# A change to a kernel

A Trainium2 kernel in raw Bass. Each change is traced through the code before it is run; then its result is given, and at the end why.

## The inputs

From the reference program:

~~~python
D_MODEL = 2048
BATCH = 1
SEQ = 512
DEPTH = 2
DEC_BATCH = 8
DEC_SEQ = 4
PAST_LEN = 2048
PAGE_SIZE = 128
N_A_LAYERS = DEPTH // 2
N_B_LAYERS = DEPTH - N_A_LAYERS
CONV_WIDTH = 3
CONV_DIM = D_MODEL
N_HEADS = 8
HEAD_DIM = D_MODEL // (2 * N_HEADS)
V_DIM = 2 * HEAD_DIM
QK_DIM = N_HEADS * 2 * HEAD_DIM
ATTN_DIM = N_HEADS * V_DIM
ROT_DIM = HEAD_DIM // 4
ROPE_THETA = 500000.0
Q_BLOCK = 128
EPS = 1e-6
LAMBDA_INITS = tuple(0.8 - 0.6 * math.exp(-0.3 * (N_A_LAYERS + j)) for j in range(N_B_LAYERS))
kernel_name = 'yoco_shortconv_diffattn_step'
_drawn_inputs = setup_inputs
def setup_inputs(seed: int = 0) -> dict:
    key = jax.random.key(seed)
    ks = jax.random.split(key, 20)
    f32 = jnp.float32
    n_pages = PAST_LEN // PAGE_SIZE
    n_used = DEC_BATCH * n_pages
    n_phys = n_used + max(1, n_used // 4)
    def nrm(k, shape, scale):
        return jax.random.normal(k, shape, f32) * scale
    def gain(k, shape):
        return 1.0 + 0.02 * jax.random.normal(k, shape, f32)
    page_table = jax.random.permutation(ks[0], n_phys)[:n_used].reshape(DEC_BATCH, n_pages).astype(jnp.int32)
    return {
        'x_prompt': nrm(ks[1], (BATCH, SEQ, D_MODEL), 1.0),
        'x_sample': nrm(ks[2], (DEC_BATCH, DEC_SEQ, D_MODEL), 1.0),
        'state_conv': nrm(ks[3], (N_A_LAYERS, DEC_BATCH, CONV_WIDTH - 1, CONV_DIM), 1.0),
        'cache_k': nrm(ks[4], (n_phys, PAGE_SIZE, N_HEADS, 2, HEAD_DIM), 1.0),
        'cache_v': nrm(ks[5], (n_phys, PAGE_SIZE, N_HEADS, V_DIM), 1.0),
        'page_table': page_table,
        'norm_a': gain(ks[6], (N_A_LAYERS, D_MODEL)),
        'w_in_a': nrm(ks[7], (N_A_LAYERS, D_MODEL, 4 * CONV_DIM), D_MODEL ** -0.5),
        'conv_w': nrm(ks[8], (N_A_LAYERS, CONV_WIDTH, CONV_DIM), CONV_WIDTH ** -0.5),
        'w_out_a': nrm(ks[9], (N_A_LAYERS, CONV_DIM, D_MODEL), CONV_DIM ** -0.5),
        'norm_kv': gain(ks[10], (D_MODEL,)),
        'w_kv': nrm(ks[11], (D_MODEL, QK_DIM + ATTN_DIM), D_MODEL ** -0.5),
        'k_norm': gain(ks[12], (HEAD_DIM,)),
        'norm_b': gain(ks[13], (N_B_LAYERS, D_MODEL)),
        'w_in_b': nrm(ks[14], (N_B_LAYERS, D_MODEL, QK_DIM + ATTN_DIM), D_MODEL ** -0.5),
        'q_norm': gain(ks[15], (N_B_LAYERS, HEAD_DIM)),
        'lam': nrm(ks[16], (N_B_LAYERS, 4, HEAD_DIM), 0.1),
        'subln_w': gain(ks[17], (N_B_LAYERS, V_DIM)),
        'w_out_b': nrm(ks[18], (N_B_LAYERS, ATTN_DIM, D_MODEL), ATTN_DIM ** -0.5),
    }
def setup_inputs(seed=0):
    import zlib
    import numpy as np
    out = dict(_drawn_inputs(seed))
    spreads = {}
    factors = {'norm_kv': 2.833, 'k_norm': 3.044, 'norm_b': 5.992, 'q_norm': 8.0, 'subln_w': 8.0}
    for name, (base, spread) in spreads.items():
        noise = np.random.default_rng([zlib.crc32(name.encode()), seed]).standard_normal(out[name].shape)
        drawn = base * np.exp(spread * noise) if base else spread * noise
        out[name] = __import__('jax').numpy.asarray(drawn.astype(out[name].dtype))
    for name, factor in factors.items():
        out[name] = (out[name] * factor).astype(out[name].dtype)
    return out
~~~

## The kernel

This version passes the check below. Parts that the changes do not touch are left out, as marked.

~~~python
import math
from contextlib import ExitStack
import concourse.bass as bass
from concourse import mybir
F32 = mybir.dt.float32
F32R = mybir.dt.float32r
I32 = mybir.dt.int32
ALU = mybir.AluOpType
ACT = mybir.ActivationFunctionType
AX = mybir.AxisListType
ds = bass.ds
P = 128
D = 2048
KT = D // P
SEQ = 512
NSEQ, NEW = 8, 4
CONV = 3
H = 8
HC = 2 * H
HD = 128
VD = 256
PAGE = 128
NPG = 16
# ... lines 24 to 26 left out
GS = NSEQ * NEW // G
GT = GP + GS
T = G * GT
TT = SEQ // P
# ... lines 31 to 34 left out
SCALE = HD ** -0.5
# ... lines 36 to 38 left out
SLOTS = 2
class Bag:
    pass
class Chain:
    def __init__(self, eng, sem, base=0):
        self.eng, self.sem, self.base, self.n = eng, sem, base, 0
    def link(self, ins):
        ins.then_inc(self.sem, 1)
        self.n += 1
        self.eng.wait_ge(self.sem, self.base + self.n)
def after(eng, sem, n):
    if n > 0:
        eng.wait_ge(sem, n)
# ... lines 52 to 74 left out
def rsqrt(act, step, at, total, n, m, out, out_squared=None):
    act.activation(out, total, ACT.Ln, bias=m.EPSC[0:total.shape[0], 0:1], scale=1.0 / n).then_inc(step, 1)
    act.wait_ge(step, at + 1)
    if out_squared is not None:
        act.activation(out_squared, out, ACT.Exp, scale=-1.0).then_inc(step, 1)
    return act.activation(out, out, ACT.Exp, scale=-0.5).then_inc(step, 1)
def pair_memory(nc, m, ctx):
    m.WH = [ctx.enter_context(nc.sbuf_tensor(f"w_hi{s}", [P, D], F32R)) for s in range(SLOTS)]
    with nc.sbuf_tensor("w_raw", [P, 2 * SLOTS * D], F32) as raw:
# ... lines 84 to 94 left out
    def sb(name, shape, dt=F32):
        return ctx.enter_context(nc.sbuf_tensor(name, shape, dt))
# ... lines 97 to 102 left out
    m.NLAM = sb("neg_lambda", [P, 1])
    m.GSUB = sb("subln_gain", [P, 2])
    m.WORK = sb("work", [P, 6 * T])
    m.PAGES = sb("page_ids", [1, NSEQ * NPG], I32)
    m.PS = ctx.enter_context(nc.psum_tensor("psum", [P, 8, 512], F32))
    return m
def read_inputs(nc, m, d, st, following, block):
    with ExitStack() as ctx:
        def sb(name, shape, dt=F32):
            return ctx.enter_context(nc.sbuf_tensor(name, shape, dt))
# ... lines 113 to 142 left out
        def _(pool):
# ... lines 144 to 152 left out
            for k in range(0, KT, 2):
                if k == KT // 2:
                    pool.wait_ge(par_ready, 1)
                    pool.wait_ge(raw_in[0], 16)
                    pool.tensor_tensor(tiles(m.RAW[0][:, :]), tiles(m.RAW[0][:, :]),
                                       m.PAR[:, GA:GA + KT].unsqueeze(2).to_broadcast([P, KT, P]), ALU.mult).then_inc(scaled, 1)
# ... lines 159 to 162 left out
        def _(act):
# ... lines 164 to 172 left out
            for at, src, n in rows:
                act.dma_start(prow[at:at + n, :], src).then_inc(par_in, 16)
            act.dma_start(srow[:, :], d["state_conv"].rearrange("l b i c -> (l b i) c")).then_inc(par_in, 16)
            for k in range(KT):
# ... lines 177 to 179 left out
                act.activation(grouped(m.XH[:, k * T:(k + 1) * T]), xt, ACT.Copy).then_inc(xh_ready, 1)
                if k >= 2:
                    act.wait_ge((sq_used, sq_used_odd)[k % 2], k // 2)
                act.activation(grouped(sq[k % 2][:, :]), xt, ACT.Square).then_inc(sq_ready, 1)
                if k == 12:
                    act.wait_ge(scaled, 1)
                    act.activation(m.WH[0][:, :], m.RAW[0][:, :], ACT.Copy).then_inc(hi_ready, 1)
            act.wait_ge(par_t, 3)
            act.activation(lexp[:, :], m.PS[:, 6, 256:258], ACT.Exp).then_inc(lam_exp, 1)
# ... lines 189 to 193 left out
        def _(dve):
            dve.sem_inc(lo_ready, SLOTS)
            for k in range(KT):
# ... lines 197 to 199 left out
                dve.tensor_tensor(grouped(m.XL[:, xk]), m.PS[:, b:b + 2, 0:GT], grouped(m.XH[:, xk].bitcast(F32)),
                                  ALU.subtract).then_inc(xl_ready, 1)
# ... lines 202 to 210 left out
                if k == 6:
                    dve.wait_ge(par_ready, 1)
                    dve.tensor_tensor(lprod[:, :], m.PAR[:, LAM:LAM + 4:2], m.PAR[:, LAM + 1:LAM + 4:2],
                                      ALU.mult).then_inc(lam_ready, 1)
                    dve.tensor_scalar(m.GSUB[:, :], m.PAR[:, SUB:SUB + 2], 1.0 - LAM_INIT, None, ALU.mult).then_inc(dve_step, 1)
# ... lines 216 to 219 left out
            dve.tensor_tensor(m.WL[0][:, :], m.RAW[0][:, :], m.WH[0][:, :].bitcast(F32), ALU.subtract).then_inc(lo_ready, 1)
            dve.wait_ge(lam_exp, 1)
            dve.scalar_tensor_tensor(out=m.NLAM[:, :], in0=lexp[:, 1:2], scalar=-LAM_INIT, in1=lexp[:, 0:1],
                                     op0=ALU.add, op1=ALU.subtract).then_inc(dve_step, 1)
# ... lines 224 to 262 left out
def conv_in(nc, m, d, st, following, one, block):
    cols = CONV_IN_COLS
    NB = 4 * KT
    with ExitStack() as ctx:
        def sb(name, shape, dt=F32):
            return ctx.enter_context(nc.sbuf_tensor(name, shape, dt))
# ... lines 269 to 271 left out
        at = T + KT * GS
# ... lines 273 to 283 left out
        e_ready, yh_ready, yl_ready = sem("a_e_ready"), sem("a_yh_ready"), sem("a_yl_ready")
        lu_ready, lu_turned, lr_ready, lr_out = sem("a_lu_ready"), sem("a_lu_turned"), sem("a_lr_ready"), sem("a_lr_out")
        dve_step, granted = sem("a_dve_step"), m.granted
        one.yl_ready, one.block_done, one.evacuated, one.NB = yl_ready, block_done, evacuated, NB
# ... lines 288 to 303 left out
        def _(pool):
            def scale(j, p):
                pool.wait_ge(raw_in[p % 2], j * 32 + 16 * (p // 2 + 1))
                pool.tensor_tensor(tiles(raw[p % 2][:, :]), tiles(raw[p % 2][:, :]),
                                   m.PAR[:, GA:GA + KT].unsqueeze(2).to_broadcast([P, KT, P]),
                                   ALU.mult).then_inc(scaled, 1)
# ... lines 310 to 315 left out
        def _(act):
            def split_hi(j, p):
                if isinstance(j, int) and j * 4 + p == NB:
                    act.wait_ge(raw_in[0], 16 * (NB // 2 + 1))
                else:
                    act.wait_ge(scaled, j * 4 + (p + 1))
                act.wait_ge(block_done, j * 4 + (p + 1))
                act.activation(m.WH[p % 2][:, :], raw[p % 2][:, :], ACT.Copy).then_inc(hi_ready, 1)
            def body(j):
# ... lines 325 to 330 left out
                act.activation(ex[:, :], zs[:, :], ACT.Exp, scale=-1.0).then_inc(e_ready, 1)
                act.wait_ge(lu_turned, j + 2)
                act.activation(lastr[:, :], m.PS[0:18, 6, 0:P], ACT.Copy).then_inc(lr_ready, 1)
# ... lines 334 to 340 left out
                act.activation(st.YH[:, ds(j * T, T)], zs[:, :], ACT.Copy).then_inc(yh_ready, 1)
# ... lines 342 to 348 left out
        def _(dve):
            dve.sem_inc(evacuated, SLOTS)
            dve.sem_inc(yl_ready, 1)
# ... lines 352 to 354 left out
            def split_lo(j, p):
                dve.wait_ge(hi_ready, j * 4 + (p + 1))
                dve.wait_ge(block_done, j * 4 + (p + 1))
                dve.tensor_tensor(m.WL[p % 2][:, :], raw[p % 2][:, :], m.WH[p % 2][:, :].bitcast(F32),
                                  ALU.subtract).then_inc(lo_ready, 1)
            def body(j):
# ... lines 361 to 365 left out
                dve.tensor_tensor(grouped(cg[:, :]), psum[0][:, :, 0:GT], grouped(st.RS2[:, :]), ALU.mult).then_inc(evacuated, 1)
# ... lines 367 to 372 left out
                for g in range(G):
                    ins = dve.tensor_tensor(us[:, 4 * g:4 * g + 4, 2:6],
# ... lines 375 to 399 left out
                dve.wait_ge(yl_ready, j + 1)
                dve.tensor_tensor(grouped(zs[:, :]), psum[0][:, :, 0:GT], grouped(m.RS[:, :]), ALU.mult).then_inc(evacuated, 1)
# ... lines 402 to 410 left out
                dve.tensor_tensor(grouped(zs[:, :]), psum[1][:, :, 0:GT], grouped(cg[:, :]), ALU.mult).then_inc(evacuated, 1)
                dve.wait_ge(yh_ready, j + 1)
                dve.tensor_tensor(st.YL[:, ds(j * T, T)], zs[:, :], st.YH[:, ds(j * T, T)].bitcast(F32),
                                  ALU.subtract).then_inc(yl_ready, 1)
# ... lines 415 to 440 left out
def conv_out(nc, m, d, st, following, one, block):
    with ExitStack() as ctx:
        def sb(name, shape, dt=F32):
            return ctx.enter_context(nc.sbuf_tensor(name, shape, dt))
# ... lines 445 to 471 left out
        def _(pool):
            pool.wait_ge(one.yl_ready, KT + 1)
# ... lines 474 to 482 left out
            pool.tensor_tensor(tiles(raw[0][:, :]), tiles(raw[0][:, :]),
                               m.PAR[:, gain:gain + KT].unsqueeze(2).to_broadcast([P, KT, P]), ALU.mult).then_inc(scaled, 1)
# ... lines 485 to 487 left out
        def _(act):
            def split_hi(j, s):
                if isinstance(j, int) and j + s == KT:
                    act.wait_ge(scaled, 1)
                else:
                    act.wait_ge(raw_in[s % 2], j * 8 + 16 * (s // 2 + 1))
                act.wait_ge(block_done, j + (s + 1))
                act.activation(m.WH[s % 2][:, :], raw[s % 2][:, :], ACT.Copy).then_inc(hi_ready, 1)
            def body(j):
                for s in range(2):
                    split_hi(j, s + 1)
                    act.wait_ge(x1_ready, j + (s + 1))
                    act.activation(m.XH[:, ds((j + s) * T, T)], x1[s][:, :], ACT.Copy).then_inc(xh_ready, 1)
# ... lines 501 to 503 left out
                    act.activation(sq[:, :], x1[s][:, :], ACT.Square).then_inc(sq_ready, 1)
# ... lines 505 to 517 left out
        def _(dve):
            dve.sem_inc(lo_ready, SLOTS + 1)
            dve.sem_inc(x1_split, 1)
            def split_lo(j, s):
                dve.wait_ge(hi_ready, j + (s + 1))
                dve.wait_ge(block_done, j + (s + 1))
                dve.tensor_tensor(m.WL[s % 2][:, :], raw[s % 2][:, :], m.WH[s % 2][:, :].bitcast(F32),
                                  ALU.subtract).then_inc(lo_ready, 1)
            def body(j):
                for s in range(2):
# ... lines 528 to 538 left out
                    dve.tensor_tensor(m.XL[:, xj], x1[s][:, :], m.XH[:, xj].bitcast(F32), ALU.subtract).then_inc(x1_split, 1)
# ... lines 540 to 543 left out
        def _(pe):
            pe.sem_inc(block_done, SLOTS)
            def column(j, s, wait):
# ... lines 547 to 550 left out
                else:
                    pe.wait_ge(one.evacuated, one.NB + SLOTS - 1 + s)
                    waits = {0: (one.yl_ready, KT), KT - 1: (one.yl_ready, KT + 1)}
# ... lines 554 to 581 left out
FIRST_UNIT_STEP = KT + 2
# ... lines 583 to 588 left out
def units_of(n):
    at = n - FIRST_UNIT_STEP
    if not 0 <= at < len(UNITS_IN_STEP):
        return {}
    first, many = sum(UNITS_IN_STEP[:at]), UNITS_IN_STEP[at]
# ... lines 594 to 596 left out
def moves_in(half):
# ... lines 598 to 601 left out
    return n + (units_of(n).get("A") != unit)
class Softmax:
    def __init__(self, nc, m, d, st):
        def sem(name):
            return new_sem(nc, m, name)
        def work(n, rows=P):
            self.at += n
            return m.WORK[0:rows, self.at - n:self.at]
        self.m, self.d, self.st, self.at = m, d, st, 0
        self.pr, self.prn = work(NPG * HQ), work(NSEQ * HQ, NT)
        self.wt = [work(NPG * WQ) for f in range(2)]
        self.mx, self.den, self.inv, self.mdiag = work(HQ), work(HQ), work(HQ), work(HQ, HQ)
# ... lines 614 to 620 stand in the diff
        self.new_scored, self.new_masked = sem("new_scored"), sem("new_masked")
        self.max_ready, self.max_turned, self.diag_ready = sem("max_ready"), sem("max_turned"), sem("diag_ready")
        self.max_spread, self.shifted, self.exp_ready = sem("max_spread"), sem("shifted"), sem("exp_ready")
# ... lines 624 to 628 left out
    def part(self, f):
        return self.pr[:, f * 512:(f + 1) * 512].rearrange("p (g x) -> p g x", g=NPG)
    def new_of(self, i):
        return self.prn[:, i * HQ:(i + 1) * HQ]
    def masks(self, pool):
# ... lines 634 to 640 left out
        pool.affine_select(out=by_seq, in_=by_seq, compare_op=ALU.is_ge, fill=BIG, base=0,
                           pattern=[[NEW, NSEQ], [1, NEW]], channel_multiplier=-1).then_inc(self.const_step, 1)
# ... lines 643 to 645 left out
        pool.affine_select(out=by_seq, in_=by_seq, compare_op=ALU.is_ge, fill=BIG, base=0,
                           pattern=[[-NEW, NSEQ], [0, NEW]], channel_multiplier=1).then_inc(self.const_ready, 1)
# ... lines 648 to 652 left out
    def exp(self, act, i):
        act.wait_ge(self.shifted, i * 2 + 2)
        act.activation(self.pr, self.pr, ACT.Exp, scale=SCALE).then_inc(self.exp_ready, 1)
        act.activation(self.new_of(i), self.new_of(i), ACT.Exp, scale=SCALE).then_inc(self.exp_ready, 1)
    def group_new(self, act, i):
# ... lines 658 to 661 left out
        for c in range(4):
            at = slice(c * 2 * NEW, (c + 1) * 2 * NEW)
# ... lines 664 to 674 left out
    def max(self, dve, i):
        dve.wait_ge(self.probs_in, 16 * (i + 1))
        dve.tensor_reduce(self.mx.rearrange("p (f x) -> p f x", f=2),
                          self.pr.rearrange("p (f g x) -> p f x g", f=2, g=NPG), AX.X, ALU.max).then_inc(self.max_ready, 1)
    def diag(self, dve, i):
        dve.wait_ge(self.max_turned, i + 1)
        self.chain.link(dve.tensor_reduce(self.mc, self.turned_max, AX.X, ALU.max))
        dve.tensor_scalar(self.mdiag, self.m.IDENT[0:HQ, 0:HQ], self.mc, None, ALU.mult).then_inc(self.diag_ready, 1)
    def shift(self, dve, i):
        dve.wait_ge(self.max_spread, i + 1)
        top = self.spread
        for f in range(2):
            ins = dve.tensor_tensor(self.part(f), self.part(f), top[:, f * WQ:(f + 1) * WQ].unsqueeze(1).to_broadcast([P, NPG, WQ]),
                                    ALU.subtract)
        ins.then_inc(self.shifted, 1)
        dve.tensor_tensor(self.new_of(i), self.new_of(i), top[0:NT, :], ALU.subtract).then_inc(self.shifted, 1)
    def sum(self, dve, i):
        dve.wait_ge(self.exp_ready, i * 2 + 2)
        dve.tensor_reduce(self.den.rearrange("p (f x) -> p f x", f=2),
                          self.pr.rearrange("p (f g x) -> p f x g", f=2, g=NPG), AX.X, ALU.add).then_inc(self.den_ready, 1)
    def weights(self, dve, i):
# ... lines 696 to 698 left out
        inv, link = self.inv, self.chain.link
# ... lines 700 to 724 left out
    def spread_max(self, pe, i):
        pe.wait_ge(self.diag_ready, i + 1)
        pe.matmul(self.spread, self.m.ONES[0:HQ, :], self.mdiag, start=True, stop=True, skip_group_check=True).then_inc(self.max_spread, 1)
    def sum_probs(self, pe, i):
        pe.wait_ge(self.den_ready, i + 1)
        pe.matmul(self.sums, self.m.ONES[:, :], self.den, start=True, stop=False, skip_group_check=True)
        pe.matmul(self.sums, self.m.ONES[0:NT, :], self.new_of(i), start=False, stop=True,
                  skip_group_check=True).then_inc(self.den_sum, 1)
def project_and_score(nc, m, d, st, soft, one, block):
    N = len(KINDS) * KT
    two = Bag()
    with ExitStack() as ctx:
        def sb(name, shape, dt=F32):
            return ctx.enter_context(nc.sbuf_tensor(f"h_{name}", shape, dt))
# ... lines 739 to 844 left out
        def _(act):
# ... lines 846 to 863 left out
            def split_hi(n):
                after(act, block_done, n - 1)
                if n == 1:
                    act.wait_ge(one.o_block_done, KT + SLOTS)
                act.wait_ge(scaled, n // 2 + 1)
                src = tiles(m.RAW[1]) if n == 1 else columns(m.PAIR_RAW, n)
                act.activation(tiles(m.WH[n % 2][:, :]), src, ACT.Copy).then_inc(hi_ready, 1)
            def store(n):
# ... lines 872 to 876 left out
                if turns(n):
# ... lines 878 to 885 left out
                    act.activation(rp, m.PS[:, ROWS, :], ACT.Copy).then_inc(rows_ready, 1)
                    act.activation(rs, m.PS[0:GS, SROWS, 0:G * P], ACT.Copy).then_inc(rows_ready, 1)
                    act.wait_ge(rows_ready, turns_before(n) * 2 + 2)
                    act.dma_start(out_p[kind][:, :, local * P:(local + 1) * P],
                                  rp.rearrange("p (t c) -> p t c", t=TT)).then_inc(out, 16)
                    act.dma_start(out_s[kind][:, :, local * P:(local + 1) * P],
                                  rs.rearrange("p (g c) -> p g c", g=G)).then_inc(out, 16)
            def square(n):
# ... lines 894 to 898 left out
                if normed(n):
                    act.activation(r[s][:, :], plain[s][:, :], ACT.Square).then_inc(sq_ready, 1)
                else:
                    act.activation(r[s][:, :], plain[s][:, :], ACT.Exp, scale=-1.0).then_inc(r_step, 2)
# ... lines 903 to 965 left out
        def _(dve):
            chain = Chain(dve, dve_step)
            soft.chain = Chain(dve, soft.dve_soft)
            def split_lo(n):
                dve.wait_ge(hi_ready, n)
                src = tiles(m.RAW[1]) if n == 1 else columns(m.PAIR_RAW, n)
                dve.tensor_tensor(columns(m.PAIR_LO, n), src, tiles(m.WH[n % 2][:, :].bitcast(F32)), ALU.subtract).then_inc(lo_ready, 1)
            def evacuate(n):
                s = n % 2
                dve.wait_ge(block_done, n + 1)
                if kind_of(n) == "v":
                    after(dve, turned, turns_before(n - 1))
                    after(dve, scratch_out[s], 16 * kept_in_slot(n))
                    dve.tensor_tensor(grouped(tile[s][:, :]), psum[s][:, :, 0:GT], grouped(m.RS[:, :]), ALU.mult).then_inc(evacuated, 1)
                else:
                    dve.tensor_tensor(grouped(plain[s][:, :]), psum[s][:, :, 0:GT], grouped(m.RS[:, :]), ALU.mult).then_inc(evacuated, 1)
# ... lines 982 to 1170 left out
def attend_and_project(nc, m, d, st, soft, one, two, block):
    NR = 5
    NV = NSEQ * NPG
    B = 32
# ... lines 1175 to 1180 stand in the diff
    STARTS = [FIRST + sum(BPS[:n]) for n in range(DONE + 1)]
    assert STARTS[DONE] == NV and DONE + 4 == NP and sum(map(sum, TILES_AFTER.values())) == KT
    with ExitStack() as ctx:
        def sb(name, shape, dt=F32):
            return ctx.enter_context(nc.sbuf_tensor(name, shape, dt))
# ... lines 1186 to 1196 stand in the diff
            pass
        lo1 = sb("wo_lo1", [P, 2 * D], F32R)
        after_heads = sb("after_heads", [P, 3 * 1024])
        pp = [sb("prompt_probs0", [P, 1024])[:, :]]
        ring = [sb(f"ring{s}", [P, D]) for s in range(NR)]
        with nc.sbuf_tensor("wo_raw0", [P, 2 * D], F32) as raw0:
            pass
# ... lines 1204 to 1209 stand in the diff
        zh = heads[:, 6 * 1024:7 * 1024]
        xr = [after_heads[:, s * SEQ:(s + 1) * SEQ] for s in range(2)]
        x2 = [after_heads[:, 1024 + s * SEQ:1024 + (s + 1) * SEQ] for s in range(2)]
        rows = after_heads[:, 2048:2048 + SEQ]
        raw, lo = [raw0[:, :], raw1[:, :]], [lo0[:, :], lo1[:, :]]
        pr, wt, wtn4 = soft.pr, soft.wt, soft.wtn4
        pages, pmx, pden, pinv, mask_diag = m.PAGES, soft.pmx, soft.pden, soft.pinv, soft.mask_diag
# ... lines 1217 to 1224 left out
        osb_ready, o_turned, out_taken = sem("osb_ready"), sem("o_turned"), sem("out_taken")
        inner_in, gate_in = [sem(f"head_in{f}") for f in range(2)], sem("gate_in")
        prompt_scored, prompt_maxed, prompt_exp, prompt_w = (sem("prompt_scored"), sem("prompt_maxed"), sem("prompt_exp"),
                                                             sem("prompt_w"))
        prompt_turned, prompt_wt, o_done, o_taken = sem("prompt_turned"), sem("prompt_wt"), sem("o_done"), sem("o_taken")
        osq_ready, osq_sum, o_ln, normed, y_ready, yh_ready, yl_ready = (sem("osq_ready"), sem("osq_sum"), sem("o_ln"), sem("normed"),
                                                                         sem("y_ready"), sem("yh_ready"), sem("yl_ready"))
        dve_prompt, dve_tail = sem("b_dve_prompt"), sem("b_dve_tail")
# ... lines 1233 to 1240 stand in the diff
            eng.wait_ge(page_in[n % NR], 16 * (n // NR + 1))
        def weights_at(p, c):
            return (c // 2 * NPG + p) * (WQ // 2) + c % 2 * 2 * NEW
        def columns(bufs, n):
            return tiles(bufs[n // 2 % 2])[:, :, n % 2 * P:(n % 2 + 1) * P]
        def place(v):
            if v < FIRST:
# ... lines 1248 to 1253 stand in the diff
            cache_v = d["cache_v"].rearrange("n p h e -> n p (h e)")
            wout = d["w_out_b"][0]
            def load_pair(p):
                if p == 0:
                    sp.wait_ge(two.unit_scored, UNITS)
                    sp.wait_ge(two.half_out, 32 * NSEQ)
                    sp.wait_ge(two.last_out, 64)
                elif p == 1:
                    sp.wait_ge(prompt_scored, H * TT)
# ... lines 1263 to 1268 left out
            def load_x(n):
                if n < 2:
                    sp.wait_ge(prompt_scored, H * TT)
# ... lines 1272 to 1288 left out
            for n in range(NV + KT):
                load_page(n)
                if n == FIRST - 4 * NR:
                    load_pair(0)
                if n == FIRST + 1:
# ... lines 1294 to 1301 left out
                        load_x(x)
        @block.gpsimd
        def _(pool):
# ... lines 1305 to 1317 stand in the diff
            for c in range(4):
                pool.dma_start(vnew[c * B:(c + 1) * B, :],
                               d["new_v_sample"].rearrange("b t h e -> (b t) (h e)")[:, c * 512:(c + 1) * 512]).then_inc(vnew_in, 16)
# ... lines 1321 to 1324 left out
        def _(act):
            out_p = d["y_prompt"].rearrange("o (t p) c -> p (o t) c", p=P)
            out_s = d["y_sample"].rearrange("b t c -> (b t) c")
            def take_rows(i):
                act.wait_ge(out_done, i + 1)
                after(act, o_turned, i)
                act.activation(osb[:, :], m.PS[:, OUT, :], ACT.Copy).then_inc(osb_ready, 1)
            def load_inner(r):
                if r >= H:
                    return
                after(act, o_done, r - 1)
                if r == 0:
                    act.wait_ge(two.block_done, two.N - 2)
                    for f in range(2):
                        act.wait_ge(two.scratch_out[f], 16 * two.kept[f])
                act.wait_ge(two.rows_out, 32 * (two.turns - KT + min(2 * r + 2, KT - 2)))
                if r == H - 1:
                    act.wait_ge(two.last_out, 64)
                if r == 1:
                    act.wait_ge(two.block_done, two.N)
                for dst, src in ((qh, d["q_scratch"]), (kh, d["k_scratch"])):
                    act.dma_start(dst[r % 2].rearrange("p (c t) -> p c t", c=2),
                                  src.rearrange("m p t -> p m t")[:, 2 * r:2 * r + 2, :]).then_inc(inner_in[r % 2], 16)
                act.dma_start(vh[r % 2].rearrange("p (t e) -> p t e", t=TT),
                              d["new_v_prompt"].rearrange("o (t p) h e -> p (o t) (h e)", p=P)[:, :, r * VD:(r + 1) * VD]
                              ).then_inc(inner_in[r % 2], 16)
            def load_gate(r):
                act.dma_start(zh.rearrange("p (c t) -> p c t", c=2),
                              d["z_scratch"].rearrange("m p t -> p m t")[:, 2 * r:2 * r + 2, :]).then_inc(gate_in, 16)
            def prompt_exps(r, x):
                qb = rows_of(x)
# ... lines 1356 to 1363 stand in the diff
                act.activation(pwt.rearrange("p (b t) -> p b t", b=TT)[:, 0:qb + 1, qb * P:(qb + 1) * P],
# ... lines 1365 to 1384 stand in the diff
                    act.wait_ge(turned, n + 1)
                    after(act, rows_out, n * 16)
                    act.activation(rows, m.PS[:, BB + n % 2, :], ACT.Copy).then_inc(rows_ready, 1)
# ... lines 1388 to 1413 stand in the diff
                        square_o(H - 1)
                        norm_o(H - 1)
                    split_hi(n + 1)
                if j == 1 and n == 0:
                    split_y(H - 1)
                if j == 2:
                    store(n - 1)
            def seq_step(i, p):
                if p == 0 and i:
                    take_rows(i - 1)
                if p == 7 and i + 1 < NSEQ:
                    soft.exp(act, i + 1)
                if p == 13 and i + 1 < NSEQ:
                    soft.group_new(act, i + 1)
                    soft.load(act, i + 2, two.half_out)
            load_inner(0)
            two.move_scores(2 * NSEQ - 1)
            two.store(two.N - 3)
            two.store(two.N - 2)
            load_inner(1)
# ... lines 1434 to 1436 left out
            act.wait_ge(two.half_out, 32 * NSEQ)
# ... lines 1438 to 1451 left out
            act.wait_ge(out_taken, NSEQ)
            act.activation(pr[:, 0:HC * NT], ost[:, :], ACT.Square).then_inc(fin_sq, 1)
# ... lines 1454 to 1466 left out
        def _(dve):
            prompt = Chain(dve, dve_prompt)
            def take_out(i):
                dve.wait_ge(o_turned, i + 1)
                for t in range(4):
                    ins = dve.tensor_copy(
                        ost[:, :].rearrange("p (c t x) -> p c t x", c=4, t=4)[:, :, t, i * NEW:(i + 1) * NEW],
                        m.PS[:, TRN, t * P:(t + 1) * P].rearrange("p (c x) -> p c x", c=4)[:, :, (t // 2) * NEW:(t // 2 + 1) * NEW])
# ... lines 1475 to 1500 stand in the diff
                    dve.tensor_tensor(columns(lo, n), columns(raw, n), tiles(wh[n % 2][:, :].bitcast(F32)), ALU.subtract).then_inc(lo_ready, 1)
            def add_x(n):
                if n >= 0:
                    dve.wait_ge(block_done, n + 1)
                    dve.wait_ge(x_in[n % 2], 16 * (n // 2 + 1))
                    after(dve, turned, n - 1)
# ... lines 1507 to 1523 stand in the diff
                        take_o(H - 1)
                    add_x(n - 1)
# ... lines 1526 to 1532 stand in the diff
                        soft.max(dve, i + 1)
                    if p == 3:
                        soft.diag(dve, i + 1)
                    if p == 6:
                        soft.shift(dve, i + 1)
                    if p == 9:
                        soft.sum(dve, i + 1)
# ... lines 1540 to 1545 stand in the diff
                    head_step(r, j)
                else:
                    block_step(n, q)
                seq_step(v // NPG, v % NPG)
            block_step(DONE, 0)
            take_out(NSEQ - 1)
# ... lines 1552 to 1557 left out
            for e in range(2):
                tail.link(dve.tensor_tensor(o4[:, :, e, :], o4[:, :, e, :], r3, ALU.mult))
                dve.tensor_tensor(z4[:, :, e, :], o4[:, :, e, :], z4[:, :, e, :], ALU.mult).then_inc(ys_ready, 1)
# ... lines 1561 to 1567 left out
        def _(pe):
# ... lines 1569 to 1572 left out
            def project(n, part, parts):
                for at in range(part * NM // parts, (part + 1) * NM // parts):
                    low, k, x = ORDER[at]
                    if at == 0:
                        pe.wait_ge(hi_ready, n + 1)
                        if n < 2:
                            pe.wait_ge(o_taken, H)
                            pe.wait_ge(yl_ready, H - 1)
                        else:
                            pe.wait_ge(x2_ready, n - 1)
                    if at == 2 * early:
                        pe.wait_ge(lo_ready, n + 1)
                    if at == 3 * early and n == 0:
                        pe.wait_ge(yl_ready, H)
                    w = columns(lo, n)[:, k, :] if low else wh[n % 2][:, k * P:(k + 1) * P]
                    last = pe.matmul(m.PS[:, A + n % 2, :], w, (yh, yl)[x][:, k * SEQ:(k + 1) * SEQ], start=(at == 0),
                                     stop=(at == NM - 1), skip_group_check=True)
                if part == parts - 1:
                    last.then_inc(block_done, 1)
            def turn_x2(n):
                if n >= 0:
                    pe.wait_ge(x2_ready, n + 1)
                    after(pe, rows_ready, n - 1)
                    for t in range(TT):
                        last = pe.transpose(m.PS[:, BB + n % 2, t * P:(t + 1) * P], x2[n % 2][:, t * P:(t + 1) * P], m.IDENT[:, :])
                    last.then_inc(turned, 1)
# ... lines 1599 to 1605 stand in the diff
            def prompt_scores(r, x):
# ... lines 1607 to 1622 stand in the diff
                pe.wait_ge(prompt_w, r * TT + x + 1)
                after(pe, prompt_wt, r * TT + x)
                if r == 0 and x == 0:
                    pe.wait_ge(two.rows_ready, 2 * two.turns)
                for kb in range(qb + 1):
                    last = pe.transpose(m.PS[:, PWT, kb * P:(kb + 1) * P], pp[x % 2][:, kb * P:(kb + 1) * P], m.IDENT[:, :])
                last.then_inc(prompt_turned, 1)
            def prompt_out(r):
                pe.wait_ge(prompt_wt, r * TT + TT)
                for e in range(2):
                    for kb in range(TT):
                        last = pe.matmul(m.PS[:, A + e, kb * P:SEQ], vh[r % 2][:, kb * VD + e * P:kb * VD + (e + 1) * P],
                                         pwt[:, kb * SEQ + kb * P:(kb + 1) * SEQ], start=(kb == 0), stop=(kb == TT - 1),
                                         skip_group_check=True)
# ... lines 1637 to 1643 stand in the diff
                last.then_inc(osq_sum, 1)
            def use_page(v):
                i, p = v // NPG, v % NPG
# ... lines 1647 to 1650 left out
                for c in range(4):
                    last = pe.matmul(m.PS[c * B:c * B + 2 * NEW, OUT, :], wt[i % 2][:, weights_at(p, c):weights_at(p, c) + 2 * NEW],
                                     ring[v % NR][:, c * 512:(c + 1) * 512], start=(p == 0), stop=False, skip_group_check=True)
                last.then_inc(v_used, 1)
            def use_new(i):
# ... lines 1656 to 1658 left out
                for c in range(4):
                    last = pe.matmul(m.PS[c * B:c * B + 2 * NEW, OUT, :], wtn4[i % 2][:, c * 2 * NEW:(c + 1) * 2 * NEW], vnew,
                                     start=False, stop=True, skip_group_check=True)
                last.then_inc(out_done, 1)
            def use_tile(k):
                page_landed(pe, NV + k)
                for c in range(4):
                    last = pe.matmul(m.PS[c * B:(c + 1) * B, SOUT, :], st.ZS[:, k * NT:(k + 1) * NT],
# ... lines 1667 to 1692 stand in the diff
                        soft.turn_max(pe, i + 1)
                    if p == 5:
                        soft.spread_max(pe, i + 1)
                    if p == 10:
                        soft.sum_probs(pe, i + 1)
                if p == NPG - 1:
# ... lines 1699 to 1701 left out
            for v in range(NV):
                r, j, n, q = place(v)
                if r is not None:
                    use_page(v)
                    if v == 0:
                        prompt_scores(0, 0)
# ... lines 1708 to 1731 left out
            for n in range(DONE + 1, NP):
                for q in range(4):
# ... lines 1734 to 1736 left out
                    if used == 0:
                        pe.wait_ge(ys_ready, 2)
                        pe.wait_ge(prompt_wt, H * TT)
# ... lines 1740 to 1809 left out
~~~

## The check

Each version is built for the chip and then run in the instruction-level simulator with its race detector on. The run must end, and the outputs must be finite and agree with the reference within bounds. A version can fail by a data race, a semaphore race, a deadlock, NaN or inf, wrong values, a read of memory that it has not written, or a refusal by the build. The simulator fills memory that was never written with NaN and refuses most reads of bytes that still belong to an earlier tile.

## Change 1, to the kernel above

~~~diff
--- before.py
+++ after.py
@@ -614,7 +614,7 @@
         self.mc, self.wtn = work(1, HQ), work(WQ, NT)
         self.wtn4 = [work(WQ) for f in range(2)]
         self.mask_new, self.mask_diag = work(NT, NT), work(P)
-        self.pmx, self.pden, self.pinv = work(2), work(2), work(2)
+        self.pmx, self.pden, self.pinv = ([work(2) for x in range(TT)] for a in range(3))
         assert self.at <= 6 * T
         self.const_ready, self.const_step = sem("const2_ready"), sem("const2_step")
         self.probs_in, self.wtn_ready = sem("probs_in"), sem("wtn_ready")
@@ -1175,6 +1175,7 @@
     HP = 9
     BPS = [5] * 8 + [4] * 4
     NP = KT
+    LAST_NORM = 2
     FIRST = H * HP
     DONE = len(BPS)
     TILES_AFTER = {DONE + 1: [2, 1, 2, 1], DONE + 2: [1, 2, 1, 1], DONE + 3: [1, 1, 2, 1]}
@@ -1186,11 +1187,11 @@
         def sem(name):
             return new_sem(nc, m, name)
         yh, yl = sb("ay_hi", [P, KT * SEQ], F32R), sb("ay_lo", [P, KT * SEQ], F32R)
-        with nc.sbuf_tensor("wo_hi_first", [P, D], F32):
+        with nc.sbuf_tensor("o_early", [P, D], F32) as o_even:
             with nc.sbuf_tensor("norm_early", [P, D], F32) as early:
                 pass
         wh = [sb(f"wo_hi{s}", [P, D], F32R) for s in range(2)]
-        o = sb("prompt_o", [P, 1024])[:, :]
+        o_odd = sb("prompt_o", [P, 1024])
         with nc.sbuf_tensor("heads", [P, 7 * 1024], F32) as heads:
             pass
         with nc.sbuf_tensor("wo_raw1", [P, 2 * D], F32) as raw1:
@@ -1204,6 +1205,7 @@
         lo0 = sb("wo_lo0", [P, 2 * D], F32R)
         pp.append(sb("prompt_probs1", [P, 1024])[:, :])
         pwt = sb("prompt_weights", [P, 2048])[:, :]
+        o = [(o_even[:, 0:1024], o_odd[:, :])[r % 2] for r in range(H)]
         ro = [early[:, 1024:1536]] * (H - 1) + [pwt[:, 1536:2048]]
         osq = [early[:, 0:1024]] * (H - 1) + [pwt[:, 0:1024]]
         qh, kh, vh = ([heads[:, (3 * f + n) * 1024:(3 * f + n + 1) * 1024] for f in range(2)] for n in range(3))
@@ -1233,8 +1235,11 @@
         fin_sq, fin_sum, fin_r, ys_ready = sem("fin_sq"), sem("fin_sum"), sem("fin_r"), sem("ys_ready")
         xs1_in, s_done, s_copied, s_out = sem("xs1_in"), sem("s_done"), sem("s_copied"), sem("s_out")
         A, BB, PWT, TRN, SOUT = 0, 2, 4, 7, 4
-        def score_bank(x):
-            return (BB, A)[x % 2]
+        def scores_of(x):
+            n = (rows_of(x) + 1) * P
+            if x < 2:
+                return m.PS[:, (BB, A)[x]:(BB, A)[x] + 2, 0:n]
+            return m.PS[:, BB + x - 2, 0:2 * n].rearrange("p (c n) -> p c n", c=2)
         def rows_of(x):
             return TT - 1 - x
         def page_landed(eng, n):
@@ -1248,6 +1253,13 @@
                 return v // HP, v % HP, None, None
             n = max(x for x in range(DONE) if STARTS[x] <= v)
             return None, None, n, v - STARTS[n]
+        def squares_at(r):
+            return FIRST + 1 if r == H - 1 else (r + 1) * HP + 2
+        def turned_at(i):
+            v = (i + 1) * NPG + 1
+            while any(squares_at(r) <= v <= squares_at(r) + (LAST_NORM if r < H - 1 else 0) for r in range(H)):
+                v += 1
+            return v
         @block.sync
         def _(sp):
             n_phys = d["cache_v"].shape[0]
@@ -1305,13 +1317,13 @@
             def gate(r):
                 pool.wait_ge(gate_in, r * 16 + 16)
                 pool.wait_ge(o_ln, r * 2 + 2)
-                o3 = o.rearrange("p (e t) -> p e t", e=2)
+                o3 = o[r].rearrange("p (e t) -> p e t", e=2)
                 pool.tensor_tensor(o3, o3, ro[r].unsqueeze(1).to_broadcast([P, 2, SEQ]), ALU.mult).then_inc(normed, 1)
                 pool.wait_ge(normed, r + 1)
-                pool.tensor_tensor(o, o, zh, ALU.mult).then_inc(y_ready, 1)
+                pool.tensor_tensor(o[r], o[r], zh, ALU.mult).then_inc(y_ready, 1)
                 pool.wait_ge(yh_ready, r + 1)
                 at = slice(r * 2 * SEQ, (r + 1) * 2 * SEQ)
-                pool.tensor_tensor(yl[:, at], o, yh[:, at].bitcast(F32), ALU.subtract).then_inc(yl_ready, 1)
+                pool.tensor_tensor(yl[:, at], o[r], yh[:, at].bitcast(F32), ALU.subtract).then_inc(yl_ready, 1)
             pool.wait_ge(two.evacuated, two.N)
             pool.wait_ge(two.rows_out, 32 * (two.turns - 2))
             pool.wait_ge(two.last_out, 64)
@@ -1356,8 +1368,8 @@
                 n = (qb + 1) * P
                 act.wait_ge(prompt_maxed, r * TT + x + 1)
                 for c in range(2):
-                    act.activation(pp[x % 2][:, c * SEQ:c * SEQ + n], m.PS[:, score_bank(x) + c, 0:n], ACT.Exp, scale=SCALE,
-                                   bias=pmx[:, c:c + 1], accum_out=pden[:, c:c + 1]).then_inc(prompt_exp, 1)
+                    act.activation(pp[x % 2][:, c * SEQ:c * SEQ + n], scores_of(x)[:, c, :], ACT.Exp, scale=SCALE,
+                                   bias=pmx[x][:, c:c + 1], accum_out=pden[x][:, c:c + 1]).then_inc(prompt_exp, 1)
             def prompt_weights(r, x):
                 qb = rows_of(x)
                 act.wait_ge(prompt_turned, r * TT + x + 1)
@@ -1365,20 +1377,22 @@
                                m.PS[:, PWT, 0:(qb + 1) * P].rearrange("p (b t) -> p b t", t=P), ACT.Copy).then_inc(prompt_wt, 1)
             def square_o(r):
                 act.wait_ge(o_taken, r + 1)
-                act.activation(osq[r], o, ACT.Square).then_inc(osq_ready, 1)
+                act.activation(osq[r], o[r], ACT.Square).then_inc(osq_ready, 1)
             def norm_o(r):
                 act.wait_ge(osq_sum, r + 1)
                 after(act, y_ready, r)
                 rsqrt(act, o_ln, r * 2, m.PS[:, TRN, :], VD, m, ro[r])
             def split_y(r):
                 act.wait_ge(y_ready, r + 1)
-                act.activation(yh[:, r * 2 * SEQ:(r + 1) * 2 * SEQ], o, ACT.Copy).then_inc(yh_ready, 1)
+                act.activation(yh[:, r * 2 * SEQ:(r + 1) * 2 * SEQ], o[r], ACT.Copy).then_inc(yh_ready, 1)
                 if r + 1 < H:
                     load_gate(r + 1)
             def split_hi(n):
                 if n < NP:
                     act.wait_ge(pair_in[n // 2 % 2], 16 * (n // 4 + 1))
                     after(act, block_done, n - 1)
+                    if n == 0:
+                        act.wait_ge(yl_ready, H - 1)
                     act.activation(tiles(wh[n % 2][:, :]), columns(raw, n), ACT.Copy).then_inc(hi_ready, 1)
             def store(n):
                 if n >= 0:
@@ -1388,26 +1402,30 @@
                     act.wait_ge(rows_ready, n + 1)
                     act.dma_start(out_p[:, :, n * P:(n + 1) * P], rows.rearrange("p (t c) -> p t c", t=TT)).then_inc(rows_out, 16)
             def head_step(r, j):
-                if j == 0 and r:
-                    load_inner(r + 1)
-                    square_o(r - 1)
-                if j == 0 and r == H - 1:
-                    split_hi(0)
+                if j == 0:
+                    if r:
+                        load_inner(r + 1)
+                        square_o(r - 1)
+                    prompt_exps(r, 1)
                 if j == 1:
                     prompt_weights(r, 0)
+                    prompt_exps(r, 2)
+                if j == 4:
+                    prompt_weights(r, 1)
+                    prompt_exps(r, 3)
                     if r:
                         norm_o(r - 1)
-                if j == 2:
-                    prompt_exps(r, 1)
-                if j in (4, 6):
-                    prompt_weights(r, j // 2 - 1)
-                    prompt_exps(r, j // 2)
-                if j == 5 and r:
-                    split_y(r - 1)
+                if j == 5:
+                    prompt_weights(r, 2)
                 if j == 7:
                     prompt_weights(r, 3)
-                if j == 8 and r + 1 < H:
-                    prompt_exps(r + 1, 0)
+                if j == 8:
+                    if r + 1 < H:
+                        prompt_exps(r + 1, 0)
+                    if r:
+                        split_y(r - 1)
+                    if r == H - 1:
+                        split_hi(0)
             def block_step(n, j):
                 if j == 0:
                     if n == 0:
@@ -1475,26 +1493,25 @@
                 ins.then_inc(out_taken, 1)
             def prompt_max(r, x):
                 qb = rows_of(x)
-                n, s = (qb + 1) * P, score_bank(x)
                 dve.wait_ge(prompt_scored, r * TT + x + 1)
                 for c in range(2):
-                    dg = m.PS[:, s + c, qb * P:n]
+                    dg = scores_of(x)[:, c, qb * P:(qb + 1) * P]
                     ins = dve.tensor_tensor(dg, dg, mask_diag, ALU.add)
                 prompt.link(ins)
-                prompt.link(dve.tensor_reduce(pmx, m.PS[:, s:s + 2, 0:n], AX.X, ALU.max))
-                dve.tensor_scalar(pmx, pmx, -SCALE, None, ALU.mult).then_inc(prompt_maxed, 1)
+                prompt.link(dve.tensor_reduce(pmx[x], scores_of(x), AX.X, ALU.max))
+                dve.tensor_scalar(pmx[x], pmx[x], -SCALE, None, ALU.mult).then_inc(prompt_maxed, 1)
             def prompt_mix(r, x):
                 n, w = (rows_of(x) + 1) * P, pp[x % 2]
                 dve.wait_ge(prompt_exp, r * (2 * TT) + (2 * x + 2))
-                prompt.link(dve.reciprocal(pinv, pden))
-                prompt.link(dve.tensor_scalar(w[:, SEQ:SEQ + n], w[:, SEQ:SEQ + n], pinv[:, 1:2], m.NLAM[:, 0:1],
+                prompt.link(dve.reciprocal(pinv[x], pden[x]))
+                prompt.link(dve.tensor_scalar(w[:, SEQ:SEQ + n], w[:, SEQ:SEQ + n], pinv[x][:, 1:2], m.NLAM[:, 0:1],
                                               ALU.mult, ALU.mult))
-                dve.scalar_tensor_tensor(out=w[:, 0:n], in0=w[:, 0:n], scalar=pinv[:, 0:1], in1=w[:, SEQ:SEQ + n],
+                dve.scalar_tensor_tensor(out=w[:, 0:n], in0=w[:, 0:n], scalar=pinv[x][:, 0:1], in1=w[:, SEQ:SEQ + n],
                                          op0=ALU.mult, op1=ALU.add).then_inc(prompt_w, 1)
             def take_o(r):
                 dve.wait_ge(o_done, r + 1)
-                after(dve, yl_ready, r)
-                dve.tensor_copy(o.rearrange("p (e t) -> p e t", e=2), m.PS[:, A:A + 2, :]).then_inc(o_taken, 1)
+                after(dve, yl_ready, r - 1)
+                dve.tensor_copy(o[r].rearrange("p (e t) -> p e t", e=2), m.PS[:, A:A + 2, :]).then_inc(o_taken, 1)
             def split_lo(n):
                 if n < NP:
                     dve.wait_ge(hi_ready, n + 1)
@@ -1507,17 +1524,24 @@
                     dve.tensor_tensor(x2[n % 2], m.PS[:, A + n % 2, :], xr[n % 2], ALU.add).then_inc(x2_ready, 1)
             def head_step(r, j):
                 if j == 0:
-                    prompt_mix(r, 0)
                     if r:
                         take_o(r - 1)
-                if j == 1 and r == H - 1:
-                    split_lo(0)
-                if j in (2, 4, 6):
-                    prompt_max(r, j // 2)
-                if j in (3, 5, 7):
-                    prompt_mix(r, j // 2)
-                if j == 8 and r + 1 < H:
+                    prompt_max(r, 1)
+                if j == 1:
+                    prompt_max(r, 2)
+                if j == 2:
+                    prompt_mix(r, 1)
+                if j == 3:
+                    prompt_max(r, 3)
+                if j in (4, 5):
+                    prompt_mix(r, j - 2)
+                if j == 6 and r + 1 < H:
                     prompt_max(r + 1, 0)
+                if j == 8:
+                    if r + 1 < H:
+                        prompt_mix(r + 1, 0)
+                    else:
+                        split_lo(0)
             def block_step(n, j):
                 if j == 0:
                     if n == 0:
@@ -1526,7 +1550,7 @@
                 if j == 1:
                     split_lo(n + 1)
             def seq_step(i, p):
-                if p == 2 and i:
+                if i and i * NPG + p == turned_at(i - 1):
                     take_out(i - 1)
                 if i + 1 < NSEQ:
                     if p == 0:
@@ -1540,6 +1564,7 @@
                     if p == 12:
                         soft.weights(dve, i + 1)
             prompt_max(0, 0)
+            prompt_mix(0, 0)
             for v in range(NV):
                 r, j, n, q = place(v)
                 if r is not None:
@@ -1599,7 +1624,7 @@
             def turn_rows(i):
                 pe.wait_ge(osb_ready, i + 1)
                 after(pe, out_taken, i)
-                after(pe, o_ln, 2 * min((i + 1) * NPG // HP, H) - 1)
+                after(pe, o_ln, 2 * sum(squares_at(r) <= turned_at(i) for r in range(H)) - 1)
                 for t in range(4):
                     last = pe.transpose(m.PS[:, TRN, t * P:(t + 1) * P], osb[:, t * P:(t + 1) * P], m.IDENT[:, :])
                 last.then_inc(o_turned, 1)
@@ -1607,16 +1632,16 @@
                 qb = rows_of(x)
                 if x == 0:
                     pe.wait_ge(inner_in[r % 2], 48 * (r // 2 + 1))
-                    after(pe, prompt_exp, r * (2 * TT) - 2)
+                    after(pe, prompt_exp, r * (2 * TT))
                     if r == 0:
                         pe.wait_ge(two.evacuated, two.N)
                 elif x == 1:
                     after(pe, o_taken, r)
                 else:
-                    pe.wait_ge(prompt_exp, r * (2 * TT) + 2 * (x - 1))
+                    pe.wait_ge(prompt_exp, r * (2 * TT) + 2)
                 for c in range(2):
-                    last = pe.matmul(m.PS[:, score_bank(x) + c, 0:(qb + 1) * P], qh[r % 2][:, c * SEQ + qb * P:c * SEQ + (qb + 1) * P],
-                                     kh[r % 2][:, c * SEQ:c * SEQ + (qb + 1) * P], start=True, stop=True)
+                    last = pe.matmul(scores_of(x)[:, c, :], qh[r % 2][:, c * SEQ + qb * P:c * SEQ + (qb + 1) * P],
+                                     kh[r % 2][:, c * SEQ:c * SEQ + (qb + 1) * P], start=True, stop=True, skip_group_check=True)
                 last.then_inc(prompt_scored, 1)
             def prompt_turn(r, x):
                 qb = rows_of(x)
@@ -1637,7 +1662,7 @@
                 last.then_inc(o_done, 1)
             def prompt_squares(r):
                 pe.wait_ge(osq_ready, r + 1)
-                after(pe, out_taken, ((r + 1) * HP - 1) // NPG)
+                after(pe, out_taken, sum(turned_at(i) < squares_at(r) for i in range(NSEQ)))
                 for e in range(2):
                     last = pe.matmul(m.PS[:, TRN, :], m.ONES[:, :], osq[r][:, e * SEQ:(e + 1) * SEQ],
                                      start=(e == 0), stop=(e == 1))
@@ -1667,26 +1692,27 @@
                                      ring[(NV + k) % NR][:, c * 512:(c + 1) * 512], start=(k == 0), stop=False, skip_group_check=True)
                 last.then_inc(v_used, 1)
             def head_step(r, j):
+                if j == 0:
+                    prompt_scores(r, 1)
                 if j == 1:
-                    if r:
-                        prompt_turn(r, 0)
-                    prompt_scores(r, 1)
-                    if r:
-                        prompt_squares(r - 1)
-                if j == 2 and r == 0:
                     prompt_turn(r, 0)
-                if j in (3, 5):
-                    prompt_scores(r, (j + 1) // 2)
-                if j in (4, 6):
-                    prompt_turn(r, j // 2 - 1)
+                    prompt_scores(r, 2)
+                if j == 2 and r:
+                    prompt_squares(r - 1)
+                if j == 3:
+                    prompt_scores(r, 3)
+                if j == 4:
+                    prompt_turn(r, 1)
+                if j == 5:
+                    prompt_turn(r, 2)
+                if j == 6 and r + 1 < H:
+                    prompt_scores(r + 1, 0)
                 if j == 7:
                     prompt_turn(r, 3)
-                    if r + 1 < H:
-                        prompt_scores(r + 1, 0)
                 if j == 8:
                     prompt_out(r)
             def seq_step(i, p):
-                if p == 1 and i:
+                if i and i * NPG + p == turned_at(i - 1):
                     turn_rows(i - 1)
                 if i + 1 < NSEQ:
                     if p == 2:
~~~

### Trace

1. Hunks in order.
 - `Softmax`: `pmx`, `pden`, `pinv` become lists of TT=4 two-column pieces of `WORK`.
 - `LAST_NORM = 2` is added.
 - SBUF: `wo_hi_first` becomes `o_early` (`o_even`), same size; `prompt_o` becomes `o_odd`; `o[r]` alternates between them.
 - `scores_of(x)` replaces `score_bank`: x=0 in banks 2,3; x=1 in banks 0,1; x=2 in bank 2; x=3 in bank 3.
 - `squares_at` and `turned_at` decide who holds bank 7 (`TRN`).
 - Pool, ACT and DVE use `o[r]`, `pmx[x]`, `pden[x]`, `pinv[x]`.
 - `split_hi(0)` gains a `yl_ready` wait; `take_o` waits for one head less.
 - `head_step` is reordered on ACT, DVE and PE.
 - PE waits change in `turn_rows`, `prompt_scores` and `prompt_squares`.

2. `WORK` size. `part` uses 512 columns per f, so HQ=64 and WQ=32. Columns: 1024 + 512 + 1024 + 256 + 1 + 32 + 64 + 32 + 128 = 3073, plus 24 = 3097. With T = 512+32 = 544, 6*T = 3264, so the assert holds. The generator yields three lists, matching three names.

3. Shapes of `scores_of`. n = 512, 384, 256, 128. x=2 views columns 0:512 of bank 2 as [P,2,256]; x=3 views 0:256 of bank 3 as [P,2,128]. Each matmul stays in one bank. Two `start=True` matmuls share bank 2: does the second spoil the first? The Trainium skill's PSUM page says the flag clears bits, not data, and nothing accumulates later. Both groups are complete, so the values stand.

4. Score bank reuse.
 - S2 and S3 wait `prompt_exp >= 8r+2`, when both exps of x=0 have left banks 2,3.
 - S0(r+1) waits 8(r+1), so E2 and E3 of head r are done. The old count, less 2, would be too small here; the line was raised.
 - S1(r) waits `o_taken >= r`, so banks 0,1 are free of head r-1's output.
 - OUT(r) waits `prompt_wt >= 4r+4`; the last of these follows T3, which follows the mix that waited for all 8 exps.
 - M3 on bank 3 may run beside E2 on bank 2: different banks.

5. Order per head, letters M max, E exp, X mix, T turn, W weights.
 - PE: j0 S1; j1 T0,S2; j2 squares(r-1); j3 S3; j4 T1; j5 T2; j6 S0(r+1); j7 T3; j8 OUT.
 - DVE: j0 take_o,M1; j1 M2; j2 X1; j3 M3; j4 X2; j5 X3; j6 M0'; j8 X0'.
 - ACT: j0 load, square, E1; j1 W0,E2; j4 W1,E3,norm; j5 W2; j7 W3; j8 E0',split_y.
 - Producers against waiters: T0 needs X0 (previous j8) and W3 (previous j7). E3 at j4 needs M3 at j3. X3 at j5 needs E3. T2 needs X2 and W1 at j4. S0' at j6 needs E3 at j4. M0' needs S0', E0' at j8 needs M0', X0' needs E0'. No printed wait in these head steps looks to a later step. The softmax waits in `seq_step` also look backward (max p0, turn p2, diag p3, spread p5, shift p6, exp p7, sum p9, sums p10).

6. New same-step pair at v=32 (r=3, j=5): ACT W2 waits for PE T2, which follows `use_page(32)`, while `take_rows` is on ACT too. Can that lock? The order of calls on ACT is left out. The old v=16 had the same pair (W3 and T3 at j=7), with the first page of a sequence, so the shape is not new.

7. `pp` reuse. E2 writes `pp[0]` right after W0 waited for T0. E3 follows W1, hence T1. E1(r+1) follows W3(r), hence T3. E0(r+1) follows W2(r), hence T2. Each is closed by `act.wait_ge(prompt_turned, ...)`.

8. `pmx[x]` of head r+1 is written after X_x(r) on DVE waited for E_x(r). `pden[x]` is rewritten by E_x(r+1), which waits for M_x(r+1), issued after X_x(r)'s linked reciprocal. Four copies allow M2 to precede X1; with one copy that would clash.

9. `o[r]` slots. `take_o(r)` overwrites o of head r-2 and waits `yl_ready >= r-1`, heads 0..r-2. For r=2: `yl_ready >= 1`, head 0 is finished. For r=7: 6, heads 0..5. The producer of 6 is split_y(5) at the end of head 6, then Pool, before v=72. `osq` is shared: square_o(r-1) follows norm_o(r-2), which waited for `osq_sum`. `ro` is guarded by `after(act, y_ready, r)`; the gate before it was released by split_y one head earlier. `load_gate(r+1)` still follows `y_ready`.

10. Overlay: `o_early` sits where `wo_hi0` goes, `norm_early` where `wo_hi1` goes. `split_hi(0)` writes `wh[0]` over o[6]. It runs after split_y(6) on ACT and now waits `yl_ready >= 7`, so Pool's last read of o[6] is done. `split_lo(0)` follows at j8 of head 7 on `hi_ready`; `project(0)` starts later. No cycle.

11. `o_even` is first written at v=9, far earlier than `wo_hi_first` was. Who held the bytes? The earlier phase's buffers and their placement are left out. PE has passed `two.evacuated`, and ACT waits `half_out` before the loop. Pending `rows_out` reads cannot be placed, so this stays a residual risk.

12. Bank 7. `squares_at`: 11,20,29,38,47,56,65,73. `turned_at`: 17,33,49→50,65→68,81,97,113. At 50 and 68, i is 3 and 4, so i-1 is 2 and 3. `turn_rows` waits `o_ln` of 1, 5, 9, 13, 15: norms at v=13,31,49,67 precede the first four, and head 7's norm follows squares(7), whose `squares_at` is 73, before 81. squares(r) waits `out_taken` of 0,1,1,2,2,3,3,4, each take_out at an earlier v. DVE's `take_out` uses the same test. `take_rows(3)` at v=64 needs turn 2 at v=50; `take_rows(4)` at 80 needs turn 3 at 68.

13. Start: DVE runs `prompt_mix(0, 0)` before the loop; it needs E0(0). ACT's call is left out, but the mix was already the next DVE operation at v=0, so the order is the same. T0(0) moves from v=1+1 to v=1, with its `rows_ready` wait kept. ACT already needed it at its own j=1.

14. `load_inner(r+1)` at j0 waits `o_done >= r`, covering the reads of head r-1 in that slot; S0(r+1) at j6 waits `inner_in`. `load_pair(1)` and `load_x` wait for 32 scores, now reached at j3 of head 7, still after all q/k reads and OUT(6).

15. Weighing: no fault follows from the printed lines. The riskiest new access is `split_hi(0)` over o[6], closed by `act.wait_ge(yl_ready, H - 1)`; the early write of `o_even` over an unseen former tenant keeps some doubt, as a data race. The forecast is that the version passes.

Verdict before the run: it passes the check (chance of passing: 77 in 100).

### Result

The version passed the check. It also gave the right result on a Trainium2 chip.

## Why change 1 passed

A near version failed with a data race:

~~~text
RaceCondition: Single-core race (core 0)
WRITE(work) without proper synchronization with prior op READ(work) which is DVE instruction #1260, but this WRITE is only synchronized with DVE instructions through #1259.
[cut]
~~~

From that version to this one (the hunks that bear on the fault; 6 others are left out):

~~~diff
--- before.py
+++ after.py
@@ -615,5 +615,5 @@
         self.wtn4 = [work(WQ) for f in range(2)]
         self.mask_new, self.mask_diag = work(NT, NT), work(P)
-        self.pmx, self.pden, self.pinv = [work(2) for x in range(TT)], [work(2) for x in range(TT)], work(2)
+        self.pmx, self.pden, self.pinv = ([work(2) for x in range(TT)] for a in range(3))
         assert self.at <= 6 * T
         self.const_ready, self.const_step = sem("const2_ready"), sem("const2_step")
@@ -1496,8 +1504,8 @@
                 n, w = (rows_of(x) + 1) * P, pp[x % 2]
                 dve.wait_ge(prompt_exp, r * (2 * TT) + (2 * x + 2))
-                prompt.link(dve.reciprocal(pinv, pden[x]))
-                prompt.link(dve.tensor_scalar(w[:, SEQ:SEQ + n], w[:, SEQ:SEQ + n], pinv[:, 1:2], m.NLAM[:, 0:1],
+                prompt.link(dve.reciprocal(pinv[x], pden[x]))
+                prompt.link(dve.tensor_scalar(w[:, SEQ:SEQ + n], w[:, SEQ:SEQ + n], pinv[x][:, 1:2], m.NLAM[:, 0:1],
                                               ALU.mult, ALU.mult))
-                dve.scalar_tensor_tensor(out=w[:, 0:n], in0=w[:, 0:n], scalar=pinv[:, 0:1], in1=w[:, SEQ:SEQ + n],
+                dve.scalar_tensor_tensor(out=w[:, 0:n], in0=w[:, 0:n], scalar=pinv[x][:, 0:1], in1=w[:, SEQ:SEQ + n],
                                          op0=ALU.mult, op1=ALU.add).then_inc(prompt_w, 1)
             def take_o(r):
~~~

The place that could most easily break is the pair `prompt_mix(r, 2)` and `prompt_mix(r, 3)`. DVE now issues them at steps 4 and 5 by `if j in (4, 5):`, with no `prompt_max` between.

Each mix ends in a `scalar_tensor_tensor` that reads `pinv` and increments only `prompt_w`. DVE does not wait on that semaphore in the printed code. The next mix opens with `dve.reciprocal`, whose `prompt_exp` wait covers ACT's work but not this read.

With the near version's single `pinv`, that reciprocal overwrites the scalar with no wait that covers the earlier read. The message fits: a WRITE of `work`, synchronized through #1259, against a READ at #1260. This pair is likely, since the message does not name it.

`pinv[x]` puts neighbouring mixes in different columns. The same piece is reused a head later, after linked operations have waited on later DVE completions.

The kernel before the change also had a single `pinv`, but a `prompt_max` with two `link` waits stood between any two mixes. The rule comes from the message: a DVE write needs a wait or an explicit drain that covers the earlier DVE read. What the near version would do on a chip was not run. The bank 7 lines that also differ do not match a message about `work`.

The trace in hindsight. The forecast was right, but no step examined the deciding buffer. Step 8 argues the reuse of `pmx` and `pden` and leaves out `pinv`, although step 5 lists X2 at j4 and X3 at j5.

Step 8's remark "Four copies allow M2 to precede X1; with one copy that would clash" holds, though it names no accesses. M2 would overwrite a single `pmx` that ACT's E1 may still read as `bias`, and E2, released by M2, could overwrite a single `pden` before X1's reciprocal reads it.

The recount of step 12 holds: turns at 17, 33, 50, 68, 81, 97 and 113. So does the 3097 of 3264 columns in step 2.

Step 6 rested on left-out ACT call order and step 11 on unseen former tenants of `o_even`. The passing check settles both for this build.

To carry over. When a reordering puts two uses of one DVE scratch scalar next to each other, check whether a DVE wait covers the last read of the first before the second's write. A removed neighbour may have supplied that wait through its `link` calls.
